# A change to a kernel

A Trainium2 kernel in Tile for eight cores. Each change is traced through the code before it is run; then its result is given, and at the end why.

## The inputs

From the reference program:

~~~python
D_MODEL = 2048
BATCH = 1
SEQ = 256
DEPTH = 2
N_MIXERS = 2
POOL_WINDOWS = (2, 4, 8, 16)
N_POOL_GROUPS = len(POOL_WINDOWS)
POOL_GROUP = D_MODEL // N_POOL_GROUPS
HEAD_DIM = 128
N_HEADS = D_MODEL // HEAD_DIM
MOBA_BLOCK = 256
MOBA_TOPK = 3
Q_CHUNK = 16
REL_BUCKETS = 32
REL_MAX_DIST = 128
D_FF = 5632
CONV_WIDTH = 3
EPS = 1e-6
NEG = -1e30
N_POOL_LAYERS = (DEPTH + N_MIXERS - 1) // N_MIXERS
N_MOBA_LAYERS = DEPTH // N_MIXERS
kernel_name = 'hybrid_pool_moba_convffn_adaln'
_drawn_inputs = setup_float32
def setup_float32(seed: int = 0) -> dict:
    key = jax.random.key(0)
    ks = jax.random.split(key, 16)
    D, F, G = D_MODEL, D_FF, POOL_GROUP
    nrm = jax.random.normal
    return {
        'x': nrm(ks[0], (BATCH, SEQ, D), jnp.float32),
        'c': nrm(ks[1], (BATCH, D), jnp.float32),
        'norm_g': 1.0 + 0.05 * nrm(ks[2], (DEPTH, 2, D), jnp.float32),
        'w_ada': 0.5 * D ** -0.5 * nrm(ks[3], (DEPTH, D, 6 * D), jnp.float32),
        'b_ada': 0.02 * nrm(ks[4], (DEPTH, 6 * D), jnp.float32),
        'pool_w': G ** -0.5 * nrm(ks[5], (N_POOL_LAYERS, N_POOL_GROUPS, G, G), jnp.float32),
        'pool_scale': 1.0 + 0.1 * nrm(ks[6], (N_POOL_LAYERS, D), jnp.float32),
        'w_qkv': D ** -0.5 * nrm(ks[7], (N_MOBA_LAYERS, D, 3 * D), jnp.float32),
        'w_o': D ** -0.5 * nrm(ks[8], (N_MOBA_LAYERS, D, D), jnp.float32),
        'rel_table': 0.5 * nrm(ks[9], (REL_BUCKETS, N_HEADS), jnp.float32),
        'w_up': D ** -0.5 * nrm(ks[10], (DEPTH, D, 2 * F), jnp.float32),
        'conv_w': CONV_WIDTH ** -0.5 * nrm(ks[11], (DEPTH, CONV_WIDTH, 2 * F), jnp.float32),
        'conv_b': 0.02 * nrm(ks[12], (DEPTH, 2 * F), jnp.float32),
        'w_down': F ** -0.5 * nrm(ks[13], (DEPTH, F, D), jnp.float32),
        'final_g': 1.0 + 0.05 * nrm(ks[14], (D,), jnp.float32),
    }
def setup_float32(seed=0):
    import zlib
    import numpy as np
    out = dict(_drawn_inputs(seed))
    spreads = {}
    factors = {'conv_b': 7.128}
    for name, (base, spread) in spreads.items():
        noise = np.random.default_rng([zlib.crc32(name.encode()), seed]).standard_normal(out[name].shape)
        drawn = base * np.exp(spread * noise) if base else spread * noise
        out[name] = __import__('jax').numpy.asarray(drawn.astype(out[name].dtype))
    for name, factor in factors.items():
        out[name] = (out[name] * factor).astype(out[name].dtype)
    return out
def setup_inputs():
    return {k: jnp.asarray(v).astype(jnp.bfloat16) for k, v in setup_float32(0).items()}
~~~

## The kernel

This version passes the check below.

~~~python
import numpy as np
import concourse.bass as bass
import concourse.tile as tile
from concourse import mybir
BF = mybir.dt.bfloat16
F32 = mybir.dt.float32
ACTF = mybir.ActivationFunctionType
ALU = mybir.AluOpType
AX = mybir.AxisListType
ENG = mybir.EngineType
ALL = [list(range(8))]
D = 2048
S = 256
F = 5632
FC = F // 8
EPS = 1e-6
NEG = -1e30
BUCKET_START = [0, 1, 2, 3, 4, 5, 6, 7, 8, 9, 10, 11, 12, 13, 14, 15,
                16, 19, 21, 24, 27, 31, 35, 40, 46, 52, 59, 67, 77, 87, 99, 113]
def input_shard_spec():
    ax = ("core_a", "core_b", "hbm")
    return {"w_down": (None, ax, None), "w_o": (None, None, ax)}
def _window_consts():
    out = np.zeros((4, S, S), np.float32)
    for g, w in enumerate((2, 4, 8, 16)):
        for t in range(S):
            lo = max(t + 1 - w, 0)
            out[g, lo:t + 1, t] = 1.0 / (t + 1 - lo)
            out[g, t, t] -= 1.0
    return out
def _onehot():
    oh = np.zeros((33, 384), np.float32)
    starts = np.array(BUCKET_START)
    for i in range(384):
        n = 255 - i
        if n < 0:
            oh[32, i] = 1.0
        else:
            oh[int(np.searchsorted(starts, n, side="right")) - 1, i] = 1.0
    return oh
def kernel(tc, ins, outs):
    nc = tc.nc
    out = outs[0]
    nosync = mybir.DependencyInfo(mybir.DependencyClass.NoSync, mybir.DependencyReason.DATA)
    dosync = mybir.DependencyInfo(mybir.DependencyClass.Sync, mybir.DependencyReason.DATA)
    wm_dram = nc.inline_tensor(_window_consts(), name="wmconst")
    oh_dram = nc.inline_tensor(_onehot(), name="ohconst")
    id_np = np.eye(128, dtype=np.float32)
    id_dram = nc.inline_tensor(np.stack([id_np, id_np[::-1]]).copy(), name="idconst")
    pid_a = nc.scalar.snap(nc.scalar.partition_id())
    pid_s = nc.sync.snap(nc.sync.partition_id())
    from contextlib import ExitStack
    with ExitStack() as st:
        wp = st.enter_context(tc.sbuf_pool(name="w", bufs=1))
        cp = st.enter_context(tc.sbuf_pool(name="c", bufs=1))
        ap = st.enter_context(tc.sbuf_pool(name="a", bufs=1))
        pp = st.enter_context(tc.psum_pool(name="ps", bufs=1))
        dp = st.enter_context(tc.tile_pool(name="dr", bufs=1, space=bass.MemoryType.DRAM))
        st.enter_context(tc.manual_schedule(engines={ENG.PE, ENG.SP}))
        def psum(name, dt=F32, cols=512):
            return pp.tile([128, cols], dt, name=name, tag="b", bufs=8)
        DEPTH = 1100 * 1024
        stream = []
        def load(dst, src, nbytes):
            i = nc.sync.dma_start(out=dst, in_=src)
            left = DEPTH - nbytes
            for j, n in reversed(stream):
                left -= n
                if left < 0:
                    tc.add_manual_dep(i.ins, j.ins.name, dosync, reason="depth")
                    break
            stream.append((i, nbytes))
            return i
        w_ada = ins["w_ada"]
        w_up = ins["w_up"]
        w_qkv = ins["w_qkv"]
        KB = 1024
        def load_ada(l, j):
            t = wp.tile([128, 16, 256], BF, name=f"ada{l}{j}", tag="ada", bufs=5)
            src = w_ada[l, :, bass.ds(pid_s * 256 + j * D, 256)].rearrange("(p k) c -> p k c", p=128)
            for h in range(2):
                load(t[:, 8 * h:8 * h + 8, :], src[:, 8 * h:8 * h + 8, :], 512 * KB)
            return t
        def load_up(l):
            ts = [[], []]
            src = w_up[l].rearrange("(q j c p) (h n) -> p c q j h n", p=128, c=2, j=2, h=2)
            for c in range(2):
                for q in range(4):
                    t = wp.tile([128, 2, 1408], BF, name=f"up{l}{c}{q}", tag="up", bufs=8)
                    for j in range(2):
                        load(t[:, j, :].rearrange("p (h n) -> p h n", h=2), src[:, c, q, j, :, bass.ds(pid_s * FC, FC)], 352 * KB)
                    ts[c].append(t)
            return ts
        def load_down(l):
            ts = []
            for k in range(6):
                t = wp.tile([128, D], BF, name=f"dn{l}{k}", tag="dn", bufs=6)
                n = 128 if k < 5 else 64
                load(t[0:n, :], ins["w_down"][l, k * 128:k * 128 + n, :], 4 * KB * n)
                ts.append(t)
            return ts
        cond_r = cp.tile([128, 16], BF, name="cond_r")
        nc.sync.dma_start(out=cond_r[:], in_=ins["c"][0].rearrange("(p k) -> p k", p=128))
        xsrc = ins["x"][0].rearrange("(t p) d -> p t d", p=128)
        x_o = ap.tile([128, 2, 256], BF, name="x_o", tag="x_o", bufs=1)
        nc.scalar.dma_start(out=x_o[:], in_=xsrc[:, :, bass.ds(pid_a * 256, 256)])
        ident32 = cp.tile([128, 2, 128], F32, name="ident32")
        nc.scalar.dma_start(out=ident32[:], in_=id_dram[:].rearrange("a p c -> p a c"))
        vec = cp.tile([18, 256], BF, name="vec")
        nc.scalar.dma_start(out=vec[4:16, :], in_=ins["b_ada"].rearrange("l (j d) -> (l j) d", j=6)[:, bass.ds(pid_a * 256, 256)])
        nc.scalar.dma_start(out=vec[0:4, :], in_=ins["norm_g"].rearrange("a b d -> (a b) d")[:, bass.ds(pid_a * 256, 256)])
        nc.scalar.dma_start(out=vec[16:17, :], in_=ins["pool_scale"][:, bass.ds(pid_a * 256, 256)])
        nc.scalar.dma_start(out=vec[17:18, :], in_=ins["final_g"].rearrange("(o d) -> o d", o=1)[:, bass.ds(pid_a * 256, 256)])
        A = {}
        A[0, 1] = load_ada(0, 1)
        gi = pid_s // 2
        hi = pid_s % 2
        x_g = cp.tile([128, 2, 512], BF, name="x_g")
        load(x_g[:], xsrc[:, :, bass.ds(gi * 512, 512)], 256 * KB)
        wm = ap.tile([128, 2, 256], F32, name="wm", tag="wm", bufs=1)
        load(wm[:], wm_dram[bass.ds(gi, 1)].rearrange("o (k p) t -> p (o k) t", p=128), 256 * KB)
        poolw = cp.tile([128, 4, 256], BF, name="poolw")
        load(poolw[:], ins["pool_w"][0, bass.ds(gi, 1), :, bass.ds(hi * 256, 256)].rearrange("o (k p) c -> p (o k) c", p=128), 256 * KB)
        A[0, 2] = load_ada(0, 2)
        A[0, 4] = load_ada(0, 4)
        A[0, 3] = load_ada(0, 3)
        cvr = ap.tile([8, 1408], BF, name="cvr", tag="cvr", bufs=1)
        nc.sync.dma_start(out=cvr[0:6, :].rearrange("p (h n) -> p h n", h=2),
                          in_=ins["conv_w"].rearrange("l k (h n) -> (l k) h n", h=2)[:, :, bass.ds(pid_s * FC, FC)])
        nc.sync.dma_start(out=cvr[6:8, :].rearrange("p (h n) -> p h n", h=2),
                          in_=ins["conv_b"].rearrange("l (h n) -> l h n", h=2)[:, :, bass.ds(pid_s * FC, FC)])
        tab = cp.tile([33, 2], BF, name="tab")
        nc.vector.memset(tab[:], NEG)
        nc.sync.dma_start(out=tab[0:32, :], in_=ins["rel_table"][:, bass.ds(pid_s * 2, 2)])
        oh32 = cp.tile([33, 384], F32, name="oh32")
        nc.sync.dma_start(out=oh32[:], in_=oh_dram[:])
        U0 = load_up(0)
        DN0 = load_down(0)
        A[0, 5] = load_ada(0, 5)
        A[1, 0] = load_ada(1, 0)
        A[1, 1] = load_ada(1, 1)
        qkvw = [None] * 16
        qsrc = w_qkv[0].rearrange("(k p) (h c) -> p k h c", p=128, h=3)
        for c in range(2):
            for r in range(8):
                q = 2 * r + c
                t = wp.tile([128, 3, 256], BF, name=f"qkv{q}")
                load(t[:], qsrc[:, q, :, bass.ds(pid_s * 256, 256)], 192 * KB)
                qkvw[q] = t
        A[1, 2] = load_ada(1, 2)
        wo = wp.tile([128, 16, 256], BF, name="wo")
        for h in range(4):
            load(wo[:, 4 * h:4 * h + 4, :], ins["w_o"][0].rearrange("(k p) c -> p k c", p=128)[:, 4 * h:4 * h + 4, :], 256 * KB)
        A[1, 4] = load_ada(1, 4)
        A[1, 3] = load_ada(1, 3)
        U1 = load_up(1)
        A[1, 5] = load_ada(1, 5)
        DN1 = load_down(1)
        last_act = [None]
        def table(func):
            i = nc.scalar.preload_act_table(func)
            if last_act[0] is not None:
                tc.add_manual_dep(i.ins, last_act[0].ins.name, nosync, reason="table")
            return i
        def act_fn(*a, **k):
            last_act[0] = nc.scalar.activation(*a, **k)
        table(ACTF.Silu)
        identb = cp.tile([128, 2, 128], BF, name="identb")
        nc.vector.tensor_copy(identb[:], ident32[:])
        ones = cp.tile([128, 128], BF, name="ones")
        nc.vector.memset(ones[:], 1.0)
        epst = cp.tile([128, 1], F32, name="epst")
        nc.vector.memset(epst[:], EPS)
        cond = cp.tile([128, 16], BF, name="cond")
        act_fn(cond[:], cond_r[:], ACTF.Silu)
        RSQ = ACTF.Abs_reciprocal_sqrt
        table(RSQ)
        pay0 = cp.tile([128, 2], F32, name="pay0")
        for t in range(2):
            sqj = ap.tile([128, 256], BF, name="sqj", tag="sq", bufs=2)
            nc.scalar.activation(sqj[:], x_o[:, t, :], ACTF.Square, accum_out=pay0[:, t:t + 1])
        def spread(src, n, name):
            every = cp.tile([128, 8, n], F32, name=name)
            with tc.collective(replica_groups=ALL, shared_outs=[every[:]], sems=1, stream="m") as cc:
                inc = cc.remote_dma_broadcast_einops(every[:], src[:], remote_sem=cc.sems[0], repeat="R p f -> S p R f")
                cc.wait_inc(cc.sems[0], inc, acquire=[every[:]])
            return every
        pays0 = spread(pay0, 2, "pays0")
        pv = psum("pv", BF, 1024)
        for c in range(2):
            nc.tensor.transpose(pv[:, c * 18:c * 18 + 18], vec[:, c * 128:c * 128 + 128], identb[0:18, 0, 0:18])
        cols = cp.tile([128, 2, 18], F32, name="cols")
        nc.vector.tensor_copy(cols[:].rearrange("p c v -> p (c v)"), pv[:, 0:36])
        def col(v):
            return cols[:, :, v]
        X = ap.tile([128, 2, 256], F32, name="x0", tag="x", bufs=2)
        px = psum("px", BF, 1024)
        for c in range(2):
            for t in range(2):
                nc.tensor.transpose(px[:, c * 256 + t * 128:c * 256 + t * 128 + 128], x_o[:, t, c * 128:c * 128 + 128], identb[:, 0, :])
        nc.vector.tensor_copy(X[:].rearrange("p c t -> p (c t)"), px[:, 0:512])
        def ada(l, j, r):
            ps = psum(f"pa{l}{j}")
            w = A[l, j]
            for k in range(16):
                for c in range(2):
                    nc.tensor.matmul(ps[:, c:c + 1], w[:, k, c * 128:c * 128 + 128], cond[:, k:k + 1],
                                     start=(k == 0 and c == 0), stop=(k == 15), skip_group_check=True)
            nc.vector.tensor_add(r, ps[:, 0:2], col(4 + l * 6 + j))
        def ada_vec(l, j, name):
            r = cp.tile([128, 2], F32, name=name)
            ada(l, j, r[:])
            return r
        def ada_scale(l, j, gcol, dst, name):
            r = ada_vec(l, j, name)
            nc.vector.scalar_tensor_tensor(dst, r[:], 1.0, col(gcol), op0=ALU.add, op1=ALU.mult)
        a1 = cp.tile([128, 2], F32, name="a1")
        ada_scale(0, 1, 0, a1[:], "sc1")
        pays1 = spread(a1, 2, "pays1")
        ssq = cp.tile([128, 2], F32, name="ssq")
        nc.vector.reduce_sum(ssq[:], pays0[:].rearrange("p r t -> p t r"), axis=AX.X)
        rst0 = cp.tile([128, 2], F32, name="rst0")
        act_fn(rst0[:], ssq[:], RSQ, bias=epst[:], scale=1.0 / D)
        wmr = ap.tile([128, 2, 256], BF, name="wmr", tag="wmr", bufs=1)
        for k in range(2):
            nc.vector.tensor_scalar_mul(wmr[:, k, :], wm[:, k, :], rst0[:, k:k + 1])
        pds = []
        for q in range(2):
            pd = psum(f"pd{q}")
            for jj in range(2):
                j = q * 2 + jj
                for k in range(2):
                    nc.tensor.matmul(pd[:, jj * 256:jj * 256 + 256], x_g[:, k, j * 128:j * 128 + 128], wmr[:, k, :],
                                     start=(k == 0), stop=(k == 1))
            pds.append(pd)
        a1g = cp.tile([128, 2, 2], F32, name="a1g")
        gv = nc.vector.snap(nc.vector.partition_id() // 2)
        nc.vector.tensor_copy(a1g[:], pays1[:, bass.ds(gv * 2, 2), :])
        dT = ap.tile([128, 4, 256], BF, name="dT", tag="act", bufs=1)
        for q in range(2):
            nc.vector.tensor_scalar_mul(dT[:, q * 2, :], pds[q][:, 0:256], a1g[:, q, 0:1])
            nc.scalar.mul(dT[:, q * 2 + 1, :], pds[q][:, 256:512], a1g[:, q, 1:2])
        py = psum("py")
        for k in range(4):
            for c in range(2):
                nc.tensor.matmul(py[:, c * 256:c * 256 + 256], poolw[:, k, c * 128:c * 128 + 128], dT[:, k, :],
                                 start=(k == 0 and c == 0), stop=(k == 3), skip_group_check=True)
        g1 = ada_vec(0, 2, "g1")
        gs1 = cp.tile([128, 2], F32, name="gs1")
        nc.vector.tensor_mul(gs1[:], g1[:], col(16))
        def residual_send(Xold, ps, g, name):
            Xn = ap.tile([128, 2, 256], F32, name=name, tag="x", bufs=2)
            z = ap.tile([128, 2, 256], BF, name=name + "z", tag="z", bufs=2)
            sq = ap.tile([128, 2, 256], BF, name=name + "sq", tag="sq2", bufs=2)
            row = ap.tile([1, 256], BF, name=name + "row", tag="row", bufs=2)
            pr = psum(name + "pr")
            Z = ap.tile([128, 2, 8, 256], BF, name=name + "Z", tag="Z", bufs=2)
            R = ap.tile([8, 256], BF, name=name + "R", tag="R", bufs=2)
            for c in range(2):
                nc.vector.scalar_tensor_tensor(Xn[:, c, :], ps[:, c * 256:c * 256 + 256], g[:, c:c + 1], Xold[:, c, :],
                                               op0=ALU.mult, op1=ALU.add)
                nc.vector.tensor_copy(z[:, c, :], Xn[:, c, :])
                nc.scalar.activation(sq[:, c, :], Xn[:, c, :], ACTF.Square)
                nc.tensor.matmul(pr[:, 0:256], ones[:], sq[:, c, :], start=(c == 0), stop=(c == 1))
            nc.vector.tensor_copy(row[:], pr[0:1, 0:256])
            with tc.collective(replica_groups=ALL, shared_outs=[Z[:], R[:]], sems=3, stream="g") as cc:
                s0, s1, s2 = cc.sems
                i0 = cc.remote_dma_broadcast_einops(Z[:, 0], z[:, 0, :], remote_sem=s0, repeat="R p f -> S p R f")
                i2 = cc.remote_dma_broadcast_einops(R[:], row[:], remote_sem=s2, repeat="R p f -> S (R p) f")
                i1 = cc.remote_dma_broadcast_einops(Z[:, 1], z[:, 1, :], remote_sem=s1, repeat="R p f -> S p R f")
                cc.wait_inc(s0, i0, acquire=[Z[:, 0]])
                cc.wait_inc(s2, i2, acquire=[R[:]])
                cc.wait_inc(s1, i1, acquire=[Z[:, 1]])
            return Xn, Z, R
        def normed(Z, R, mods, name):
            ps = psum(name + "ps")
            nc.tensor.matmul(ps[:, 0:256], ones[0:8, :], R[:], start=True, stop=True)
            rst = ap.tile([128, 256], F32, name=name + "rst", tag="rst", bufs=1)
            act_fn(rst[:], ps[:, 0:256], RSQ, bias=epst[:], scale=1.0 / D)
            H = ap.tile([128, 2, 8, 256], BF, name=name + "H", tag="H", bufs=1)
            for c in range(2):
                for r in range(8):
                    tmp = ap.tile([128, 256], F32, name=name + "t", tag="ht", bufs=5)
                    nc.vector.tensor_mul(tmp[:], Z[:, c, r, :], rst[:])
                    nc.scalar.activation(H[:, c, r, :], tmp[:], ACTF.Identity, bias=mods[:, r, 2 + c:3 + c], scale=mods[:, r, c:c + 1])
            return H
        def ffn(l, H, U, DN, mid, filler):
            banks = [psum(f"u{l}{b}") for b in range(6)]
            table(ACTF.Silu)
            def mm(c, r, b, s):
                o = s * FC + b * 128
                nc.tensor.matmul(banks[b][:, s * 256:s * 256 + 256], U[c][r // 2][:, r % 2, o:o + 128], H[:, c, r, :],
                                 start=(c == 0 and r == 0 and s == 0), stop=(c == 1 and r == 7), skip_group_check=True)
            def mixed(c, r):
                for s in range(2):
                    o = s * FC + 640
                    nc.tensor.matmul(banks[5][s * 64:s * 64 + 64, 0:256], U[c][r // 2][:, r % 2, o:o + 64], H[:, c, r, :],
                                     start=(c == 0 and r == 0), stop=(c == 1 and r == 7), skip_group_check=True)
            tiles = [(b, s) for b in range(5) for s in range(2)]
            for r in range(8):
                for b, s in tiles:
                    mm(0, r, b, s)
            for c in range(2):
                for r in range(8):
                    mixed(c, r)
            mid()
            act = ap.tile([128, 6, 256], BF, name=f"act{l}", tag="act", bufs=1)
            nc.vector.memset(act[64:128, 5, :], 0.0)
            def conv(b, s, m):
                ps = banks[b][:, s * 256:s * 256 + 256]
                t = ap.tile([128, 256], F32, name=f"cv{l}", tag="ht", bufs=5)
                w = lambda v: cv[:, m, v:v + 1]
                nc.scalar.activation(t[:], ps, ACTF.Identity, bias=w(6 + l), scale=w(l * 3 + 2))
                nc.vector.scalar_tensor_tensor(t[:, 1:256], ps[:, 0:255], w(l * 3 + 1), t[:, 1:256], op0=ALU.mult, op1=ALU.add)
                nc.vector.scalar_tensor_tensor(t[:, 2:256], ps[:, 0:254], w(l * 3), t[:, 2:256], op0=ALU.mult, op1=ALU.add)
                return t
            tm = conv(5, 0, 10)
            sg = ap.tile([128, 256], F32, name=f"sg{l}", tag="sg", bufs=2)
            act_fn(sg[0:64, :], tm[64:128, :], ACTF.Silu)
            nc.vector.tensor_mul(act[0:64, 5, :], tm[0:64, :], sg[0:64, :])
            for b in range(5):
                for s in range(2):
                    for r in range(8):
                        mm(1, r, b, s)
                tv = conv(b, 0, b)
                tg = conv(b, 1, 5 + b)
                sg = ap.tile([128, 256], F32, name=f"sg{l}", tag="sg", bufs=2)
                act_fn(sg[:], tg[:], ACTF.Silu)
                nc.vector.tensor_mul(act[:, b, :], tv[:], sg[:])
            table(RSQ)
            ysend = ap.tile([128, 2, 8, 256], BF, name=f"ys{l}", tag="H", bufs=1)
            yrecv = ap.tile([128, 2, 8, 256], BF, name=f"yr{l}", tag="Z", bufs=2)
            nc.vector.memset(DN[5][64:128, :], 0.0)
            ev = [0]
            def evac(c, i, db):
                dst = ysend[:, c, 2 * i:2 * i + 2, :].rearrange("p r t -> p (r t)")
                if c == 1 and i == 3:
                    nc.scalar.copy(dst[:, 0:256], db[:, 0:256])
                    nc.vector.tensor_copy(dst[:, 256:512], db[:, 256:512])
                elif i % 2 == 0:
                    nc.scalar.copy(dst, db[:])
                else:
                    nc.vector.tensor_copy(dst, db[:])
            for c in range(2):
                db = [psum(f"d{l}{c}{i}") for i in range(4)]
                def dmm(k, i, e):
                    mt = 2 * (2 * i + e) + c
                    nc.tensor.matmul(db[i][:, e * 256:e * 256 + 256], DN[k][:, mt * 128:mt * 128 + 128], act[:, k, :],
                                     start=(k == 0 and e == 0), stop=(k == 5), skip_group_check=True)
                if c == 0:
                    for k in range(6):
                        for i in range(4):
                            for e in range(2):
                                dmm(k, i, e)
                for i in range(4):
                    if c == 1:
                        for k in range(6):
                            for e in range(2):
                                dmm(k, i, e)
                    evac(c, i, db[i])
            with tc.collective(replica_groups=ALL, shared_outs=[yrecv[:]], sems=2, stream="y") as cc:
                for c in range(2):
                    inc = cc.remote_dma_broadcast_einops(yrecv[:, c], ysend[:, c], remote_sem=cc.sems[c], rearrange="R p S f -> S p R f")
                    cc.wait_inc(cc.sems[c], inc, acquire=[yrecv[:, c]])
            ps = psum(f"y{l}")
            for c in range(2):
                for r in range(8):
                    nc.tensor.matmul(ps[:, c * 256:c * 256 + 256], identb[:, 0, :], yrecv[:, c, r, :],
                                     start=(c == 0 and r == 0), stop=(r == 7), skip_group_check=True)
                if c == 0:
                    filler()
            return ps
        M = {}
        X1, Z, R = residual_send(X, py, gs1, "x1")
        m0 = cp.tile([128, 4], F32, name="m0")
        ada_scale(0, 4, 1, m0[:, 0:2], "sc2")
        ada(0, 3, m0[:, 2:4])
        mods = spread(m0, 4, "mods0")
        H = normed(Z, R, mods, "n0")
        cv = cp.tile([128, 11, 8], F32, name="cv")
        relH = cp.tile([128, 2, 256], BF, name="relH")
        def mid0():
            pcv = psum("pcv", BF, 1024)
            for m in range(11):
                if m < 10:
                    o = (m % 5) * 128 + (m // 5) * FC
                    nc.tensor.transpose(pcv[:, m * 8:m * 8 + 8], cvr[:, o:o + 128], identb[0:8, 0, 0:8])
                else:
                    for s in range(2):
                        nc.tensor.transpose(pcv[s * 64:s * 64 + 64, 80:88], cvr[:, s * FC + 640:s * FC + 704], identb[0:8, 0, 0:8])
            nc.vector.tensor_copy(cv[:].rearrange("p m v -> p (m v)"), pcv[:, 0:88])
            ohb = cp.tile([33, 384], BF, name="ohb")
            nc.vector.tensor_copy(ohb[:], oh32[:])
            pg = psum("pg")
            nc.tensor.matmul(pg[0:2, 0:384], tab[:], ohb[:], start=True, stop=True)
            grow = cp.tile([2, 384], BF, name="grow")
            nc.vector.tensor_copy(grow[:], pg[0:2, 0:384])
            gd = dp.tile([2, 384], BF, name="gd")
            nc.gpsimd.dma_start(out=gd[:], in_=grow[:])
            gap = gd[:]
            for h in range(2):
                nc.gpsimd.dma_start(out=relH[:, h, :], in_=bass.AP(gap.tensor, gap.offset + h * 384, [[1, 128], [1, 256]]))
        m1 = cp.tile([128, 4], F32, name="m1")
        def fill0():
            M["g2"] = ada_vec(0, 5, "g2")
            ada_scale(1, 1, 2, m1[:, 0:2], "sc1b")
            ada(1, 0, m1[:, 2:4])
        py = ffn(0, H, U0, DN0, mid0, fill0)
        mods = spread(m1, 4, "mods1")
        X2, Z, R = residual_send(X1, py, M["g2"], "x2")
        H = normed(Z, R, mods, "n1")
        table(ACTF.Exp)
        qk = [psum(f"qk{h}") for h in range(2)]
        vv = psum("vv")
        def qkmm(c, r, h, u):
            nc.tensor.matmul(qk[h][:, u * 256:u * 256 + 256], qkvw[2 * r + c][:, u, h * 128:h * 128 + 128], H[:, c, r, :],
                             start=(c == 0 and r == 0 and u == 0), stop=(c == 1 and r == 7), skip_group_check=True)
        def vmm(c, r, t):
            nc.tensor.matmul(vv[:, t * 256:t * 256 + 256], H[:, c, r, t * 128:t * 128 + 128], qkvw[2 * r + c][:, 2, :],
                             start=(c == 0 and r == 0 and t == 0), stop=(c == 1 and r == 7), skip_group_check=True)
        qT = ap.tile([128, 2, 256], BF, name="qT", tag="x_o", bufs=1)
        kT = ap.tile([128, 2, 256], BF, name="kT", tag="wmr", bufs=1)
        V = ap.tile([128, 2, 256], BF, name="V")
        oT = ap.tile([128, 2, 256], BF, name="oT")
        O = ap.tile([128, 2, 8, 256], BF, name="O", tag="Z", bufs=2)
        def qk_out(h):
            nc.scalar.mul(qT[:, h, :], qk[h][:, 0:256], 128.0 ** -0.5)
            nc.vector.tensor_copy(kT[:, h, :], qk[h][:, 256:512])
        def scores(h):
            sc = psum(f"sc{h}")
            nc.tensor.matmul(sc[:, 0:256], identb[:, 1, :], relH[:, h, :], start=True, stop=False, skip_group_check=True)
            nc.tensor.matmul(sc[:, 256:384], identb[:, 1, :], relH[:, h, 128:256], start=False, stop=False, skip_group_check=True)
            nc.tensor.matmul(sc[:, 0:256], qT[:, h, 128:256], kT[:, h, :], start=False, stop=True, skip_group_check=True)
            nc.tensor.matmul(sc[:, 256:384], qT[:, h, 0:128], kT[:, h, 0:128], start=False, stop=True, skip_group_check=True)
            mx = cp.tile([128, 2], F32, name=f"mx{h}")
            nmx = cp.tile([128, 2], F32, name=f"nmx{h}")
            sm = cp.tile([128, 2], F32, name=f"sm{h}")
            rs = cp.tile([128, 2], F32, name=f"rs{h}")
            att = ap.tile([128, 3, 384], BF, name=f"att{h}", tag=("cvr", "wm")[h], bufs=1)
            pr, pn = att[:, 0, :], att[:, 1, :]
            for i, (o, n) in enumerate(((0, 256), (256, 128))):
                nc.vector.reduce_max(mx[:, i:i + 1], sc[:, o:o + n], axis=AX.X)
                nc.vector.tensor_scalar_mul(nmx[:, i:i + 1], mx[:, i:i + 1], -1.0)
                act_fn(pr[:, o:o + n], sc[:, o:o + n], ACTF.Exp, bias=nmx[:, i:i + 1], accum_out=sm[:, i:i + 1])
                nc.vector.reciprocal(rs[:, i:i + 1], sm[:, i:i + 1])
                nc.vector.tensor_scalar_mul(pn[:, o:o + n], pr[:, o:o + n], rs[:, i:i + 1])
            return att
        def attend(h, att):
            pt = psum(f"pt{h}", BF, 1024)
            for i in range(3):
                nc.tensor.transpose(pt[:, i * 128:i * 128 + 128], att[:, 1, i * 128:i * 128 + 128], identb[:, 0, :])
            PT = att[:, 2, :]
            nc.vector.tensor_copy(PT, pt[:, 0:384])
            po = psum(f"po{h}")
            hs = slice(h * 128, h * 128 + 128)
            nc.tensor.matmul(po[:, 128:256], V[:, 0, hs], PT[:, 0:128], start=True, stop=False)
            nc.tensor.matmul(po[:, 128:256], V[:, 1, hs], PT[:, 128:256], start=False, stop=True)
            nc.tensor.matmul(po[:, 0:128], V[:, 0, hs], PT[:, 256:384], start=True, stop=True)
            nc.scalar.copy(oT[:, h, :], po[:, 0:256])
        for r in range(8):
            for h in range(2):
                for u in range(2):
                    qkmm(0, r, h, u)
            for t in range(2):
                vmm(0, r, t)
        for u in range(2):
            for r in range(8):
                qkmm(1, r, 0, u)
        qk_out(0)
        for t in range(2):
            for r in range(8):
                vmm(1, r, t)
        nc.scalar.copy(V[:].rearrange("p t c -> p (t c)"), vv[:])
        pn0 = scores(0)
        for u in range(2):
            for r in range(8):
                qkmm(1, r, 1, u)
        qk_out(1)
        attend(0, pn0)
        pn1 = scores(1)
        g1b = ada_vec(1, 2, "g1b")
        attend(1, pn1)
        table(RSQ)
        with tc.collective(replica_groups=ALL, shared_outs=[O[:]], sems=2, stream="y") as cc:
            for h in range(2):
                inc = cc.remote_dma_broadcast_einops(O[:, h], oT[:, h, :], remote_sem=cc.sems[h], repeat="R p f -> S p R f")
                cc.wait_inc(cc.sems[h], inc, acquire=[O[:, h]])
        py = psum("pyo")
        def omm(h, r, c):
            nc.tensor.matmul(py[:, c * 256:c * 256 + 256], wo[:, 2 * r + h, c * 128:c * 128 + 128], O[:, h, r, :],
                             start=(h == 0 and r == 0 and c == 0), stop=(h == 1 and r == 7), skip_group_check=True)
        for r in range(8):
            for c in range(2):
                omm(0, r, c)
        m2 = cp.tile([128, 4], F32, name="m2")
        ada_scale(1, 4, 3, m2[:, 0:2], "sc2b")
        ada(1, 3, m2[:, 2:4])
        for c in range(2):
            for r in range(8):
                omm(1, r, c)
        mods = spread(m2, 4, "mods2")
        X3, Z, R = residual_send(X2, py, g1b, "x3")
        H = normed(Z, R, mods, "n2")
        def fill1():
            M["g2b"] = ada_vec(1, 5, "g2b")
        py = ffn(1, H, U1, DN1, lambda: None, fill1)
        g = M["g2b"]
        X4 = ap.tile([128, 2, 256], F32, name="x4", tag="x", bufs=2)
        zf = ap.tile([128, 2, 256], BF, name="zf", tag="z", bufs=2)
        zt = ap.tile([128, 2, 256], BF, name="zt", tag="z", bufs=2)
        sq = ap.tile([128, 2, 256], BF, name="fsq", tag="sq2", bufs=2)
        row = ap.tile([1, 256], BF, name="frow", tag="row", bufs=2)
        pr = psum("fpr")
        pz = [psum(f"pz{t}", BF, 1024) for t in range(2)]
        for c in range(2):
            nc.vector.scalar_tensor_tensor(X4[:, c, :], py[:, c * 256:c * 256 + 256], g[:, c:c + 1], X3[:, c, :],
                                           op0=ALU.mult, op1=ALU.add)
            nc.scalar.activation(sq[:, c, :], X4[:, c, :], ACTF.Square)
            nc.vector.tensor_scalar_mul(zf[:, c, :], X4[:, c, :], cols[:, c, 17:18])
            nc.tensor.matmul(pr[:, 0:256], ones[:], sq[:, c, :], start=(c == 0), stop=(c == 1))
            for t in range(2):
                nc.tensor.transpose(pz[t][:, c * 128:c * 128 + 128], zf[:, c, t * 128:t * 128 + 128], identb[:, 0, :])
        nc.vector.tensor_copy(row[:], pr[0:1, 0:256])
        nc.vector.tensor_copy(zt[:, 0, :], pz[0][:, 0:256])
        nc.scalar.copy(zt[:, 1, :], pz[1][:, 0:256])
        ZF = ap.tile([128, 2, 8, 256], BF, name="ZF", tag="Z", bufs=2)
        RF = ap.tile([8, 256], BF, name="RF", tag="R", bufs=2)
        with tc.collective(replica_groups=ALL, shared_outs=[ZF[:], RF[:]], sems=3, stream="g") as cc:
            i2 = cc.remote_dma_broadcast_einops(RF[:], row[:], remote_sem=cc.sems[2], repeat="R p f -> S (R p) f")
            cc.wait_inc(cc.sems[2], i2, acquire=[RF[:]])
            for t in range(2):
                inc = cc.remote_dma_broadcast_einops(ZF[:, t], zt[:, t, :], remote_sem=cc.sems[t], repeat="R p f -> S p R f")
                cc.wait_inc(cc.sems[t], inc, acquire=[ZF[:, t]])
        pf = psum("pf")
        for t in range(2):
            nc.tensor.matmul(pf[:, t:t + 1], RF[:, t * 128:t * 128 + 128], ones[0:8, 0:1], start=True, stop=True)
        rstf = cp.tile([128, 2], F32, name="rstf")
        act_fn(rstf[:], pf[:, 0:2], RSQ, bias=epst[:], scale=1.0 / D)
        ot = ap.tile([128, 2, D], BF, name="ot", tag="H", bufs=1)
        for t in range(2):
            for hh in range(2):
                o = slice(hh * 1024, hh * 1024 + 1024)
                src = ZF[:, t].rearrange("p r d -> p (r d)")[:, o]
                if hh == 0:
                    nc.vector.tensor_scalar_mul(ot[:, t, o], src, rstf[:, t:t + 1])
                else:
                    nc.scalar.mul(ot[:, t, o], src, rstf[:, t:t + 1])
            eng = nc.sync if t == 0 else nc.scalar
            eng.dma_start(out=out[0, t * 128:t * 128 + 128, :], in_=ot[:, t, :])
~~~

## The check

Each version is built for the chip and then run in the instruction-level simulator with its race detector on. The run must end, and the outputs must be finite and agree with the reference within bounds. A version can fail by a data race, a semaphore race, a deadlock, NaN or inf, wrong values, a read of memory that it has not written, or a refusal by the build. The simulator fills memory that was never written with NaN and refuses most reads of bytes that still belong to an earlier tile. Tile gives a tile its slot at its first write; tiles of one tag take their slots in the order in which the code first writes them, while other ready work may be reordered; a deadlock over slots is found when the kernel is built.

## Change 1, to the kernel above

~~~diff
--- before.py
+++ after.py
@@ -56,14 +56,14 @@
         ap = st.enter_context(tc.sbuf_pool(name="a", bufs=1))
         pp = st.enter_context(tc.psum_pool(name="ps", bufs=1))
         dp = st.enter_context(tc.tile_pool(name="dr", bufs=1, space=bass.MemoryType.DRAM))
-        st.enter_context(tc.manual_schedule(engines={ENG.PE, ENG.SP}))
+        st.enter_context(tc.manual_schedule(engines={ENG.PE, ENG.SP, ENG.Activation, ENG.DVE}))
         def psum(name, dt=F32, cols=512):
             return pp.tile([128, cols], dt, name=name, tag="b", bufs=8)
         DEPTH = 1100 * 1024
         stream = []
         def load(dst, src, nbytes):
             i = nc.sync.dma_start(out=dst, in_=src)
-            left = DEPTH - nbytes
+            left = (DEPTH if len(stream) > 6 else 2 * DEPTH) - nbytes
             for j, n in reversed(stream):
                 left -= n
                 if left < 0:
@@ -94,9 +94,14 @@
         def load_down(l):
             ts = []
             for k in range(6):
-                t = wp.tile([128, D], BF, name=f"dn{l}{k}", tag="dn", bufs=6)
-                n = 128 if k < 5 else 64
-                load(t[0:n, :], ins["w_down"][l, k * 128:k * 128 + n, :], 4 * KB * n)
+                if k < 5:
+                    t = wp.tile([128, D], BF, name=f"dn{l}{k}", tag="dn", bufs=5)
+                    load(t[:], ins["w_down"][l, k * 128:k * 128 + 128, :], 512 * KB)
+                else:
+                    t = wp.tile([128, D // 2], BF, name=f"dn{l}{k}", tag="dn5", bufs=1)
+                    src = ins["w_down"][l, 640:704, :].rearrange("p (i e n) -> p e i n", e=2, n=256)
+                    for e in range(2):
+                        load(t[e * 64:e * 64 + 64, :].rearrange("p (i n) -> p i n", n=256), src[:, e], 128 * KB)
                 ts.append(t)
             return ts
         cond_r = cp.tile([128, 16], BF, name="cond_r")
@@ -305,7 +310,6 @@
                     mixed(c, r)
             mid()
             act = ap.tile([128, 6, 256], BF, name=f"act{l}", tag="act", bufs=1)
-            nc.vector.memset(act[64:128, 5, :], 0.0)
             def conv(b, s, m):
                 ps = banks[b][:, s * 256:s * 256 + 256]
                 t = ap.tile([128, 256], F32, name=f"cv{l}", tag="ht", bufs=5)
@@ -317,20 +321,20 @@
             tm = conv(5, 0, 10)
             sg = ap.tile([128, 256], F32, name=f"sg{l}", tag="sg", bufs=2)
             act_fn(sg[0:64, :], tm[64:128, :], ACTF.Silu)
-            nc.vector.tensor_mul(act[0:64, 5, :], tm[0:64, :], sg[0:64, :])
+            for hf in (slice(0, 64), slice(64, 128)):
+                nc.vector.tensor_mul(act[hf, 5, :], tm[0:64, :], sg[0:64, :])
             for b in range(5):
-                for s in range(2):
+                for s in (1, 0):
                     for r in range(8):
                         mm(1, r, b, s)
+                tg = conv(b, 1, 5 + b)
                 tv = conv(b, 0, b)
-                tg = conv(b, 1, 5 + b)
                 sg = ap.tile([128, 256], F32, name=f"sg{l}", tag="sg", bufs=2)
                 act_fn(sg[:], tg[:], ACTF.Silu)
                 nc.vector.tensor_mul(act[:, b, :], tv[:], sg[:])
             table(RSQ)
             ysend = ap.tile([128, 2, 8, 256], BF, name=f"ys{l}", tag="H", bufs=1)
             yrecv = ap.tile([128, 2, 8, 256], BF, name=f"yr{l}", tag="Z", bufs=2)
-            nc.vector.memset(DN[5][64:128, :], 0.0)
             ev = [0]
             def evac(c, i, db):
                 dst = ysend[:, c, 2 * i:2 * i + 2, :].rearrange("p r t -> p (r t)")
@@ -344,17 +348,25 @@
             for c in range(2):
                 db = [psum(f"d{l}{c}{i}") for i in range(4)]
                 def dmm(k, i, e):
-                    mt = 2 * (2 * i + e) + c
-                    nc.tensor.matmul(db[i][:, e * 256:e * 256 + 256], DN[k][:, mt * 128:mt * 128 + 128], act[:, k, :],
-                                     start=(k == 0 and e == 0), stop=(k == 5), skip_group_check=True)
+                    if k < 5:
+                        mt = 2 * (2 * i + e) + c
+                        w, x = DN[k][:, mt * 128:mt * 128 + 128], act[:, k, :]
+                    else:
+                        o, hf = i * 256 + c * 128, slice(e * 64, e * 64 + 64)
+                        w, x = DN[5][hf, o:o + 128], act[hf, 5, :]
+                    nc.tensor.matmul(db[i][:, e * 256:e * 256 + 256], w, x,
+                                     start=(k == 5 and e == 0), stop=(k == 4), skip_group_check=True)
+                for i in range(4):
+                    for e in range(2):
+                        dmm(5, i, e)
                 if c == 0:
-                    for k in range(6):
+                    for k in range(5):
                         for i in range(4):
                             for e in range(2):
                                 dmm(k, i, e)
                 for i in range(4):
                     if c == 1:
-                        for k in range(6):
+                        for k in range(5):
                             for e in range(2):
                                 dmm(k, i, e)
                     evac(c, i, db[i])
@@ -438,10 +450,13 @@
             rs = cp.tile([128, 2], F32, name=f"rs{h}")
             att = ap.tile([128, 3, 384], BF, name=f"att{h}", tag=("cvr", "wm")[h], bufs=1)
             pr, pn = att[:, 0, :], att[:, 1, :]
-            for i, (o, n) in enumerate(((0, 256), (256, 128))):
+            rows = ((0, 256), (256, 128))
+            for i, (o, n) in enumerate(rows):
                 nc.vector.reduce_max(mx[:, i:i + 1], sc[:, o:o + n], axis=AX.X)
                 nc.vector.tensor_scalar_mul(nmx[:, i:i + 1], mx[:, i:i + 1], -1.0)
+            for i, (o, n) in enumerate(rows):
                 act_fn(pr[:, o:o + n], sc[:, o:o + n], ACTF.Exp, bias=nmx[:, i:i + 1], accum_out=sm[:, i:i + 1])
+            for i, (o, n) in enumerate(rows):
                 nc.vector.reciprocal(rs[:, i:i + 1], sm[:, i:i + 1])
                 nc.vector.tensor_scalar_mul(pn[:, o:o + n], pr[:, o:o + n], rs[:, i:i + 1])
             return att
~~~

### Trace

1. Hunks in order.
 - `manual_schedule` now also covers Activation and DVE, so those two engines issue in code order.
 - `load`: the first seven streamed loads get a window of 2*DEPTH bytes.
 - `load_down`: tag "dn" goes to 5 buffers. Chunk 5 moves to tag "dn5", [128, 1024], 1 buffer, filled by two DMAs into partitions 0-63 and 64-127.
 - `ffn`: the zero memsets of `act[64:128, 5]` and `DN[5][64:128]` go, and the product for chunk 5 is written to both partition halves.
 - Gate (s=1) now comes before value in the second-half matmuls and in `conv`.
 - `dmm`: k=5 is issued first, as 64-row matmuls at partition 0 or 64 according to e. The start flag moves to k=5 and stop to k=4.
 - `scores`: one loop becomes three.

2. Can code order on ACT and DVE lock up against PE order? PE already ran in code order. For its data and slots, an instruction on ACT, DVE or PE waits only for accesses or slot releases written earlier in the code. SP runs ahead, but its loads wait for consumers on other engines, and those consumers wait only for SP loads written earlier. `table` depends on `last_act[0]`, which is also earlier. Printed order is therefore a valid order, and all cores run the same code. No cycle appears.

3. Window of 2*DEPTH. DEPTH is 1,126,400 bytes. With `len(stream)` from 0 to 6 the window is 2,252,800.
 - Call 0 (ada01, first half): left = 2,252,800 - 524,288, and there is nothing to walk.
 - Call 6 (the second half of A[0,2]): 2,252,800 minus 524,288 leaves 1,728,512. The walk subtracts 524,288, then three times 262,144, leaving 417,792, then 524,288, giving -106,496. So a dependency on call 1 is added.
 - Call 7 uses DEPTH as before.
 Only a throttle changes. Data dependencies are Tile's own, so no byte loses its ordering.

4. Contents of DN[5]. `src` is `"p (i e n) -> p e i n"` with e=2, n=256, so i=4. Element (p, e, i, n) is column 512i + 256e + n, stored at tile column 256i + n in half e. `dmm` reads `o = i * 256 + c * 128`, which is global column 512i + 256e + 128c. The k<5 formula gives mt*128 = (4i + 2e + c)*128, the same. First (i=0,e=0,c=0): 0 and 0. Middle (2,1,0): 1280 and 1280. Last (3,1,1): 1920 and 1920. Each DMA moves 64 x 1024 x 2 = 128 KiB. All 128 rows are written.

5. Slots. DN1[5] takes the single "dn5" slot once the layer 0 k=5 matmuls are done. It is the last streamed load, so nothing on SP queues behind it except the output DMA, which is correctly later. Space shrinks by 2 KiB per partition.

6. Do the removed memsets leave unwritten bytes? `act[0:64, 5]` and `act[64:128, 5]` are both written by the loop over `hf`, and both halves of DN[5] by the DMAs. The k=5 matmuls read only `hf`. No NaN arises here.

7. Is `nc.vector.tensor_mul(act[hf, 5, :], tm[0:64, :], sg[0:64, :])` legal for hf=64:128? Both SBUF inputs start at partition 0, the same quadrant, so the Vector page's hang condition for inputs in different quadrants is not met. The output in another quadrant only makes the instruction held. `sg[0:64]` is the silu of the gate rows 64-127, and the value rows are 0-63. The product is right in both halves.

8. Gate before value. The start flag of `banks[b]` belongs to c==0, s==0, issued earlier in the r loop, so the c=1 order is free. Both s halves are finished in code before either `conv`. ACT and DVE reads of the one bank are serialized by Tile. The gate is still what passes through Silu.

9. Accumulation flags in `dmm`. Per bank i: k=5,e=0 has start and clears the whole bank on all four quadrants (M=128). k=5,e=1 has no start, finds clear bits in columns 256-511 and overwrites. k=0..4 then add. For c=1 all four banks get k=5 first, then k=0..4 per bank. The sums are right if the writes happen one after another.

10. Do they? The loop is
 `for i in range(4): for e in range(2): dmm(5, i, e)`.
 First trips: dmm(5,0,0) takes `DN[5][0:64, 0:128]` and `act[0:64,5]`, so array rows 0-63, and writes `db[0][:, 0:256]`. dmm(5,0,1) takes partitions 64-127, so array rows 64-127, and writes `db[0][:, 256:512]`. Middle trip i=2: the same pair into db[2]. Last trip i=3: the same pair into db[3]. Each [128, 512] fp32 tile is 2 KiB, exactly one bank, so each adjacent pair targets one bank, all quadrants, from two different row tiles.

11. Does anything order such a pair? The Trainium skill's TensorE page says that matmuls in different row groups run concurrently, starting about 4 ns apart, while 256 columns take at least 106 ns. The skill's PSUM page says that different row tiles may not access one PSUM bank at the same time, that software must keep them apart, and that two row tiles writing one bank and quadrant raise a collision at four or more columns, with no arbitration. Here there are 256 columns. Disjoint columns do not help, since the conflict goes by bank and quadrant.

12. Could Tile supply the order? Two TensorE instructions into one tile get queue order only, and that is stated as insufficient across row tiles. The code has no manual dependency or semaphore between e=0 and e=1. Nor does another matmul lie between them: the inner loop is over e.

13. Was this pattern already present? `mixed` writes one bank from two column tiles with all 128 rows, in disjoint partitions, which is the permitted case. Its `start` flags clear separate quadrants. The small-K matmuls (`ones[0:8]`, `tab`) all start at row 0. So the 64-row offset is new. Before the change, k=5 used all 128 rows with zero padding.

14. `scores`. Each of `mx`, `nmx`, `sm`, `rs` is written per column i before use, and the exps follow both maxima. `pr` and `pn` ranges are the same as before. Values are unchanged.

15. PSUM slots for c=1: four d1 banks are now first written together. The u banks are released after `conv`, and the c=0 evacuations precede in code, so eight slots suffice.

16. Weighing. Order, slots, addressing and flags hold. The one fault found is the pair of row tiles writing the same bank back to back, in layer 0 first, at dmm(5,0,0) and dmm(5,0,1). It stands on every schedule, since PE runs in code order. The forecast is a PSUM bank conflict reported as a race; the remaining doubt is whether the simulator models row-tile concurrency.

Verdict before the run: it fails with a data race (chance of passing: 27 in 100).

### Result

The version failed with a data race.

~~~text
concourse.bass_interp.WorkerRaceCondition: Worker process crashed during simulation: 1 (exit code 1), 2 (exit code 1), 3 (exit code 1), 4 (exit code 1), 5 (exit code 1), 6 (exit code 1), 7 (exit code 1), 8 (exit code 1)
Worker 1 raised bass_rust.PsumBankConflict: PSUM bank conflict (core 0): PE WRITE(d000_877) and the earlier PE WRITE(d000_877) both use PSUM bank 7, partitions 0-31, and nothing orders them: the earlier instruction is PE instruction #718 and engine PE is only synchronized with PE instructions through #556. PSUM collision: two Tensor Engine matmuls from different row tiles (stationary operands at SBUF partitions 0 and 64, tiling mode 64x128) write the same PSUM bank quadrant (partitions 0-127 and 0-127) without ordering. The PE array runs different row tiles of one tiling mode concurrently; on  [cut]
Prior Instruction I-881 :  PE Matmult wait:S[DVE_88]>=46 out=[dt.float32@d000_877_set:[[512, 128], [1, 256]]] in=[dt.bfloat16@act0_730_set+1280:[[1536, 64], [1, 256]], dt.bfloat16@dn05_185_set:[[1024, 64], [1, 128]]] start_tensor_calc=True stop_tensor_calc=False tile_size=(64, 128) tile_position=(0, 0) ldweights=False  layer=timed_kernel
Current Instruction I-882 :  PE Matmult wait:S[DVE_88]>=47 out=[dt.float32@d000_877_set+256:[[512, 128], [1, 256]]] in=[dt.bfloat16@act0_730_set+99584:[[1536, 64], [1, 256]], dt.bfloat16@dn05_185_set+65536:[[1024, 64], [1, 128]]] start_tensor_calc=False stop_tensor_calc=False tile_size=(64, 128) tile_position=(64, 0) ldweights=False  layer=timed_kernel
Prior Instruction Traceback:
File "kernel.py", line 420, in kernel
py = ffn(0, H, U0, DN0, mid0, fill0)
File "kernel.py", line 361, in ffn
dmm(5, i, e)
File "kernel.py", line 357, in dmm
nc.tensor.matmul(db[i][:, e * 256:e * 256 + 256], w, x,
~~~

## Trying a fix

Step 10 already found this fault. Prior I-881 and current I-882 are its first pair, `dmm(5, 0, 0)` and `dmm(5, 0, 1)`, both writing `d000` from SBUF partitions 0 and 64. A repair must give each bank one row half, for both `c`, while halves still alternate.

~~~diff
--- before.py
+++ after.py
@@ -100,7 +100,7 @@
                 else:
                     t = wp.tile([128, D // 2], BF, name=f"dn{l}{k}", tag="dn5", bufs=1)
-                    src = ins["w_down"][l, 640:704, :].rearrange("p (i e n) -> p e i n", e=2, n=256)
+                    src = ins["w_down"][l, 640:704, :].rearrange("p (i e n) -> p e i n", e=2, n=512)
                     for e in range(2):
-                        load(t[e * 64:e * 64 + 64, :].rearrange("p (i n) -> p i n", n=256), src[:, e], 128 * KB)
+                        load(t[e * 64:e * 64 + 64, :].rearrange("p (i n) -> p i n", n=512), src[:, e], 128 * KB)
                 ts.append(t)
             return ts
@@ -353,10 +353,11 @@
                         w, x = DN[k][:, mt * 128:mt * 128 + 128], act[:, k, :]
                     else:
-                        o, hf = i * 256 + c * 128, slice(e * 64, e * 64 + 64)
+                        o = (i // 2) * 512 + e * 256 + c * 128
+                        hf = slice((i % 2) * 64, (i % 2) * 64 + 64)
                         w, x = DN[5][hf, o:o + 128], act[hf, 5, :]
                     nc.tensor.matmul(db[i][:, e * 256:e * 256 + 256], w, x,
                                      start=(k == 5 and e == 0), stop=(k == 4), skip_group_check=True)
-                for i in range(4):
-                    for e in range(2):
+                for e in range(2):
+                    for i in range(4):
                         dmm(5, i, e)
                 if c == 0:
~~~

Banks 0 and 2 now take only the half at partition 0, banks 1 and 3 only the half at 64, so no bank sees two row tiles. For i=3, e=1, c=1 the offset 896 in half 1 is global column 1920, as before. Each bank's e=0 start still precedes e=1. Space is unchanged. The remaining risk is the step from 64-row to 128-row matmuls in one bank, or a fault hidden until now. Chance of passing: 83 in 100.

The patched version passed the check.

The pass confirms that the patched layout computes the right sums and draws no conflict, also where 64-row matmuls give way to 128-row ones in a bank; it was not run on a chip. The patch cures the fault and gives up no part of the change. "must give each bank one row half" is too strong: a real wait between the halves would also order them.

## Why change 1 failed

The rule is that different row tiles of one tiling mode run at once and may not write one PSUM bank and quadrant unless software orders them; it stands on the Trainium skill's PSUM page. Before the change, k=5 used all 128 rows with zero padding, so `dmm` had one row tile and queue order was enough. The real chip raises this error too: on trn2 such a pair gave status 1004 at four or more fp32 columns.

The trace in hindsight. The forecast was right, and steps 10 to 12 decided it. One sentence of step 2 is too wide: printed order is a valid order for ACT, DVE and PE, but not for SP, since the load of `A[1, 0]` is printed before the `ada(0, 1)` matmuls that free its slot; its conclusion, no cycle, stands. Recounted: the dependency on call 1 at -106,496 in step 3, columns 0, 1280 and 1920 in step 4, and the 2 KiB saving in step 5 all hold. Step 16's doubt, whether the simulator models row-tile concurrency, is settled by the message. Steps 2 and 15, on lock-up and the eight slots, gain support from the patched version, which keeps the manual schedule and issues k=5 to all four banks first.

To carry over. When a matmul is split into smaller row tiles, list the PSUM bank and quadrants each tile position writes: two row tiles of one tiling mode need separate banks (or quadrants) or a real synchronisation, and disjoint columns or queue order do not suffice.
